# Transformer trunk with NSA and MoBA attention, adaptive modulation and feed-forward layers

A Trainium2 kernel in Tile, and a series of changes to it. Each change is traced through the code, then its result is given.

The kernel runs `L` layers, each with a mixing sublayer (`nsa` and `moba` attention over two token tiles of 128 rows) and a feed-forward sublayer, both driven by shift, scale and gate columns computed from `c`. A `Program` records every operation with the values it reads and writes, its possible engines and its cost, and places the values on slots. Weights and activations are split into `hi` and `lo` parts, so that matmuls into the eight PSUM banks keep precision. Eighteen `big` cells are shared by many arenas, each arena listing the slots it may use. Tile orders the emitted instructions through the tiles they touch.

## The inputs

The reference program's inputs, by name, type and shape:

~~~text
x: float32 [1, 256, 1024]
c: float32 [1, 1024]
positions: int32 [1, 256]
w_ada: float32 [2, 1024, 6144]
b_ada: float32 [2, 6144]
norm_mix: float32 [2, 1024]
norm_ffn: float32 [2, 1024]
w_in: float32 [2, 1024, 4888]
nsa_q_gain: float32 [2, 64]
nsa_k_gain: float32 [2, 64]
nsa_cmp_pe: float32 [2, 32, 64]
nsa_cmp_k_w1: float32 [2, 2048, 128]
nsa_cmp_k_w2: float32 [2, 128, 64]
nsa_cmp_v_w1: float32 [2, 2048, 128]
nsa_cmp_v_w2: float32 [2, 128, 64]
moba_q_gain: float32 [2, 64]
moba_k_gain: float32 [2, 64]
w_up_nsa: float32 [2, 512, 1024]
w_up_moba: float32 [2, 512, 1024]
w_out: float32 [2, 1024, 1024]
w_ffn_in: float32 [2, 1024, 5632]
w_ffn_out: float32 [2, 2816, 1024]
~~~

## The kernel

This version passes the check below. Parts that the changes do not touch are left out, as marked.

~~~python
import random
from collections import deque
import concourse.bass as bass
import concourse.tile as tile
from concourse import mybir
from concourse.masks import make_identity
F32 = mybir.dt.float32
F32R = mybir.dt.float32r
BF16 = mybir.dt.bfloat16
I32 = mybir.dt.int32
AF = mybir.ActivationFunctionType
ALU = mybir.AluOpType
AX = mybir.AxisListType
PSUM = bass.MemoryType.PSUM
P = 128
NEG = -1e30
EPS = 1e-6
INV_FREQ = [
    1.0, 0.7498942017555237, 0.5623413324356079, 0.4216965138912201, 0.3162277638912201,
    0.23713736236095428, 0.17782793939113617, 0.1333521455526352, 0.10000000149011612,
    0.07498941570520401, 0.05623412877321243, 0.04216964915394783, 0.03162277862429619,
    0.0237137358635664, 0.017782794311642647, 0.01333521492779255, 0.009999999776482582,
# ... lines 23 to 27 left out
TWO_PI = 6.283185307179586
# ... lines 29 to 33 left out
    def __init__(self):
        self.busy, self.free_at = False, 0.0
class Slot:
    def __init__(self, ap, cells, fresh=None, spare=False):
        self.ap, self.cells, self.fresh, self.spare = ap, cells, fresh, spare
class Kind:
    def __init__(self, slots, psum=False, inturn=False):
        self.slots, self.queue, self.psum, self.inturn = slots, deque(), psum, inturn
class Val:
    def __init__(self, kind, view, name, dt):
        self.kind, self.view, self.slot, self.name, self.dt = kind, view, kind.slots[0], name, dt
        self.hist, self.ops, self.left, self.end, self.placed = [], 0, 0, 0.0, False
# ... lines 46 to 55 left out
    def __init__(self):
        self.before, self.ops = {}, []
class Ref:
    def __init__(self, val, fn, part=None):
        self.val, self.fn, self.part = val, fn, part
    def ap(self):
        return self.fn(self.val.base())
# ... lines 63 to 65 left out
    def __getitem__(self, i):
        return self._do(lambda a: a[i])
    def rearrange(self, *s, **k):
        return self._do(lambda a: a.rearrange(*s, **k))
    def bitcast(self, dt):
        return self._do(lambda a: a.bitcast(dt))
    def to_broadcast(self, s):
        return self._do(lambda a: a.to_broadcast(s))
    def of(self, part):
        return self if part is None else Ref(self.val, self.fn, (self.part or ()) + (part,))
def AP(x):
    return x.ap() if isinstance(x, Ref) else x
# ... lines 78 to 90 left out
    def rank(self, e):
        return self.level + self.boost + (FIRST if self.first and e != "PE" else 0.0)
FIRST = 1000.0
OVER = {"PE": 0.0, "DVE": 0.08, "ACT": 0.1, "POOL": 0.0, "SP": 0.0, "Q": 0.0}
LAT = {"PE": 0.24, "DVE": 0.09, "ACT": 0.09, "POOL": 0.2, "SP": 0.0, "Q": 0.0}
TABLES = ((AF.Exp, AF.Tanh), (AF.Sin,), (AF.Silu, AF.Sin, AF.Tanh), (AF.Ln,))
SETS = {"exp_and_others": (AF.Exp, AF.Tanh), "silu_and_others": (AF.Silu, AF.Sin, AF.Tanh),
        "natural_log_exp_and_others": (AF.Ln, AF.Exp)}
SIZE = {F32: 4, F32R: 4, BF16: 2, I32: 4}
class Program:
    WAIT = 0.5
    FILL, IDLE, ZERO = 1.4, 1.0, 0.23
    COLD = 5.4
    ROUNDS, RUNS, WEIGHT, FADE, START = 60, 8, 2.0, 0.95, 15.0
    RATE, REST = 350e3, 2.2
    TURN, SLACK, TALL = 0.15, 0.0, 0.05
    FLAT, STICK = (P, P), 20.0
    filler, zeros = None, None
    BIAS = {"DVE": 0.8, "POOL": 0.5}
# ... lines 110 to 112 left out
    def slots(self, kind, aps, cells=None, psum=False):
        self.kinds[kind] = Kind([Slot(a, cells[i] if cells else [Cell()]) for i, a in enumerate(aps)], psum)
    def val(self, kind, view=lambda a: a, dt=None, spare=False):
        k = self.kinds[kind]
        v = Val(k, view, kind, dt)
        v.spare = spare
        k.queue.append(v)
        self.allvals.append(v)
        return Ref(v, lambda a: a)
# ... lines 122 to 149 left out
    def ahead(self, on=True):
        prog = self
        class Ahead:
            def __enter__(self):
                self.was, prog.first = prog.first, prog.first or on
            def __exit__(self, *a):
                prog.first = self.was
        return Ahead()
# ... lines 158 to 170 left out
    def burst(self):
        prog = self
        class Burst:
            def __enter__(self):
                prog.open = Op(len(prog.ops), {"PE": (0.0, [])}, prog.key)
                prog.ops.append(prog.open)
                prog.open.stage, prog.open.boost = prog.stage, prog.boost
            def __exit__(self, *a):
                prog.open = None
        return Burst()
# ... lines 181 to 382 left out
    def turn(self, a, b):
        return self.TURN + (self.TALL if b[0] < P <= b[1] else 0.0)
# ... lines 385 to 491 left out
class Engines:
    def __init__(self, prog):
        self.p, self.nc = prog, prog.nc
        self.table, self.funcs = None, []
    def raw(self, eng, cost, fn, reads, writes):
        self.p.op({eng: (cost, [fn])}, reads, writes)
    @staticmethod
    def _psum(*rs):
        return any(isinstance(r, Ref) and r.val.kind.psum for r in rs)
    def _vec(self, engs, n, two, fn, reads, writes, psum=False, extra=0.0):
        alts = {}
        for e in engs:
            if e == "DVE":
                per = n if (two or psum) else n / 2
                alts[e] = (0.155 + per / 960 + extra, [lambda: fn(self.nc.vector)])
            else:
                alts[e] = (0.5 + n * (2.7e-3 if two else 2.0e-3) + extra, [lambda: fn(self.nc.gpsimd)])
        self.p.op(alts, reads, writes)
    def tt(self, out, a, b, op, engs=("DVE",), late=(), extra=0.0):
        self._vec(engs, cols(out), True, lambda v: v.tensor_tensor(AP(out), AP(a), AP(b), op=op),
                  [a, b, *late], [out], extra=extra)
    def stt(self, out, a, s, b, op0, op1, accum=None):
        kw = {} if accum is None else {"accum_out": accum}
        n = cols(out)
        self._vec(("DVE",), n, True,
                  lambda v: v.scalar_tensor_tensor(AP(out), AP(a), AP(s), AP(b), op0=op0, op1=op1,
                                                   **{k: AP(x) for k, x in kw.items()}),
                  [a, s, b], [out] + list(kw.values()))
    def ttr(self, out, a, b, op0, op1, init, accum, scale=1.0):
        self._vec(("DVE",), cols(out), True,
                  lambda v: v.tensor_tensor_reduce(AP(out), AP(a), AP(b), AP(scale), AP(init), op0, op1, AP(accum)),
                  [a, b, init, scale], [out, accum])
    def ts(self, out, a, s1, s2, op0, op1=None, engs=("DVE",)):
        kw = {} if op1 is None else {"op1": op1}
        self._vec(engs, cols(out), False,
                  lambda v: v.tensor_scalar(AP(out), AP(a), AP(s1), AP(s2), op0=op0, **kw),
                  [a, s1, s2], [out], psum=self._psum(a),
                  extra=0.12 if self._psum(a) and isinstance(s1, Ref) else 0.0)
    def copy(self, out, a, engs=("DVE",)):
        self._vec(engs, cols(out), False, lambda v: v.tensor_copy(AP(out), AP(a)), [a], [out], psum=self._psum(a))
    def reduce(self, out, a, op, negate=False):
        kw = {"negate": True} if negate else {}
        self._vec(("DVE",), cols(a), True, lambda v: v.tensor_reduce(AP(out), AP(a), op=op, axis=AX.X, **kw),
                  [a], [out])
    def recip(self, out, a):
        self._vec(("DVE",), cols(out), True, lambda v: v.reciprocal(AP(out), AP(a)), [a], [out])
    def act(self, out, a, func, scale=None, bias=None, accum=None, late=()):
        kw, reads = {}, [a]
        c = (0.17 if self._psum(a) else 0.215) + cols(out) / 1200
        if scale is not None:
            kw["scale"] = scale
            reads.append(scale)
            c += 0.08 if isinstance(scale, Ref) else 0.0
        if bias is not None:
            kw["bias"] = bias
            reads.append(bias)
            c += 0.08
        writes = [out]
        if accum is not None:
            kw["accum_out"] = accum
            writes.append(accum)
            c += 0.1
        op = self.p.op({"ACT": (c, [lambda: self.nc.scalar.activation(AP(out), AP(a), func,
                                                                      **{k: AP(x) for k, x in kw.items()})])},
                       reads + list(late), writes)
        if any(func in x for x in TABLES):
            op.func = func
            if self.table is not None and func in self.table.loads:
                op.preds[self.table.no] = self.table
            self.funcs.append(op)
# ... lines 562 to 572 left out
    def mm(self, out, lhsT, rhs, start, stop, cost=None):
        if cost is None:
            n = cols(rhs)
            full = str(AP(lhsT).dtype) == str(F32)
            cost = (4 * n / 2400 + 0.006) if full else n / 2400 + 0.0135
        op = self.p.op({"PE": (cost, [lambda: self.nc.tensor.matmul(AP(out), AP(lhsT), AP(rhs), start=start,
                                                                    stop=stop)])}, [lhsT, rhs], [out])
        self.formed(op, AP(lhsT).shape[0], AP(out).shape[0])
# ... lines 581 to 597 left out
    def tr(self, out, a, ident):
        op = self.p.op({"PE": (0.109, [lambda: self.nc.tensor.transpose(AP(out), AP(a), AP(ident))])}, [a, ident], [out])
        self.formed(op, AP(a).shape[0], P)
    def dma(self, out, src, q="SP", least=60000):
        o = AP(out)
        n = SIZE[o.dtype]
        for d in o.shape:
            n *= d
        n = max(n, least)
        eng = {"SP": self.nc.sync, "ACT": self.nc.scalar}[q]
        return self.p.op({q: (0.43 if q == "SP" else 0.15, [lambda: eng.dma_start(AP(out), AP(src))])},
                         [src], [out], nbytes=n)
WHOLE = (0, 3)
WHOLE_UNITS = set()
UPS_WHOLE = (False, False)
HALVED = 1
AHEAD = (1, 1, 0)
SPILL = [("kb",), ("kb",)]
SPILL_FIRST = True
ADA_PACE = [(1.5, 1.5, 1.0), (0.7, 0.7, 0.3)]
LEAD_KEY = 3.0
HBOOST = (20.0, 20.0)
HALF_BOOST = 20.0
BOOST = {"nsa": (40.0, 30.0), "moba": (10.0, 0.0)}
OUT_TURNS = [(0, 0, 0), (1, 0, 0), (0, 0, 1), (0, 1, 0), (1, 1, 0), (1, 0, 1), (0, 1, 1), (1, 1, 1)]
FFN_TURNS = [(c, k, t) for t in range(2) for c, k in ((0, 0), (1, 0), (0, 1), (1, 1))]
def trunk_kernel(tc, pools, A):
    nc = tc.nc
    cp, ps, dr = pools
    L = A["w_in"].shape[0]
    D = A["x"].shape[-1]
    S = A["x"].shape[-2]
    DH = 64
    NT = S // P
    KD = D // P
    DFF = A["w_ffn_out"].shape[1]
    KF = DFF // P
    x_in = A["x"].rearrange("b s d -> (b s) d")
    out = A["out"].rearrange("b s d -> (b s) d")
    R = Program(nc)
    E_ = Engines(R)
    tt, stt, ttr, ts, act, evac, mm, tr, dma = (E_.tt, E_.stt, E_.ttr, E_.ts, E_.act, E_.evac, E_.mm, E_.tr, E_.dma)
    def tiles(kind, n, shape, dt=F32):
        R.slots(kind, [cp.tile(list(shape), dt, name=f"{kind}{i}", tag=f"{kind}{i}") for i in range(n)])
    def const(name, shape, dt=F32):
        tiles(name, 1, shape, dt)
        return R.val(name)
    banks = [ps.tile([P, 512], F32, name=f"bank{i}", tag=f"bank{i}") for i in range(8)]
# ... lines 646 to 649 left out
    NB = 18
    big = [Cell() for _ in range(NB)]
    first = cp.tile([P, 2048], F32, name="big0_", tag="big0")
    def arena(kind, ids, spare=(), inturn=False):
        def fresh(i):
            return lambda dt: cp.tile([P, 2048], dt, name=f"{kind}{i}", tag=f"big{i}")
        R.kinds[kind] = Kind([Slot(first, [big[i]], fresh(i), i in spare) for i in ids], inturn=inturn)
    arena("raw", (0, 1, 2, 11), (11,))
    arena("lraw", (0, 1, 2, 17))
    arena("hi", (3, 4, 5, 15, 12), (15, 12))
    arena("lo", (6, 7, 8, 16, 13), (16, 13))
    arena("hp", (9, 10))
    arena("hd", (11,))
    arena("sa", (12, 13, 14, 15, 16))
    for kind in ("e", "kk", "qq", "ve", "tg"):
        arena(kind, (12, 13, 14, 15, 16), inturn=True)
    arena("yy", (17, 11, 12, 13, 14), inturn=True)
    arena("mT", (9, 10))
    arena("aT", (15, 16, 12, 13, 14, 11), inturn=True)
    tiles("aw", 3, [P, 1024])
    tiles("gbc", 1, [P, 1024])
    tiles("grow", 1, [8, P])
    R.slots("gd", [dr.tile([8, P], F32, name="gd0", tag="gd0")])
    tiles("tmp", 6, [P, 512])
    tiles("at", 3, [P, 512])
    tiles("pt", 3, [P, 512])
    tiles("vsw", 2, [P, 256])
    tiles("gates", 2, [P, 24])
    tiles("w2", 2, [P, DH])
    tiles("pcT", 2, [P, 256])
    def temp(n=512):
        return R.val("tmp", lambda a: a[:, :n])
    def small(n, tag, bufs=4):
        if tag not in R.kinds:
            tiles(tag, bufs, [P, n])
        return R.val(tag)
    def v3(t, b):
        return t.rearrange("p (a b) -> p a b", b=b)
    ident = const("ident", [P, P])
    identb = const("identb", [P, P], BF16)
    sel = const("sel", [P, 60])
    tiles("ccol", 2, [P, KD])
    mhalf = const("mhalf", [P, 1])
    crow = const("crow", [P, D])
    x = [const(f"x{t}", [P, D]) for t in range(NT)]
    NV = 2 * L * KD + L * 6 * KD + L * 16
    vecs = const("vecs", [P, NV + 35])
    rows = const("rows", [P, 256 * L])
    posi = vecs.of("pos")[:, NV:NV + 3].bitcast(I32)
    inv = vecs.of("inv")[:, NV + 3:NV + 35]
    gvec = [rows.of("g")[:, 256 * l:256 * (l + 1)] for l in range(L)]
    normT = vecs.of("norm")[:, :2 * L * KD].rearrange("p (a l k) -> p a l k", a=2, l=L)
    bT = vecs.of("b")[:, 2 * L * KD:8 * L * KD].rearrange("p (l s k) -> p l s k", l=L, s=6)
    peT = vecs.of("pe")[:, 8 * L * KD:NV].rearrange("p (l j) -> p l j", l=L)
    sincos = const("sincos", [P, 2, 3, 32])
    nsin = const("nsin", [P, 3, 2, 32])
    maskf = const("maskf", [P, 2 * P])
    zb = R.zeros = const("zb", [P, P], BF16)
    maskc = const("maskc", [P, NT, 256], BF16)
    rowv = const("rowv", [P, 1])
    hk = const("hk", [P, 64])
    hv = const("hv", [P, 128])
    kbd_tok = const("kbd_tok", [64, 128])
    vbd = [const(f"vbd{u}", [P, 128]) for u in range(2)]
    kbd = const("kbd", [P, 64])
    def pool_memset(v, val, eng="POOL"):
        e = {"POOL": nc.gpsimd, "DVE": nc.vector}[eng]
        E_.raw(eng, 0.2, lambda: e.memset(AP(v), val), [], [v])
    ada, mods = {}, {}
    def ada_tiles(l):
        if l not in ada:
            r, mod = {}, {}
            for nm, kind in (("m", 0), ("f", 3)):
                v = const(f"mod_{nm}{l}", [P, 2, KD])
                mod[kind] = v
                r["sh_" + nm] = v[:, 0]
                r["A_" + nm] = v[:, 1]
            ada[l], mods[l] = r, mod
        return mods[l], ada[l]
    def ada_dot(w, l, kind, k, col):
        by = normT[:, kind // 3, l, k:k + 1] if kind in (1, 4) else 0.5
        ttr(w, w, crow, ALU.mult, ALU.add, bT[:, l, kind, k:k + 1], col, by)
    def ada_ready():
        ts(normT, normT, 0.5, None, ALU.mult)
        for a, kind in enumerate((1, 4)):
            b, nv = bT[:, :, kind], normT[:, a]
            stt(b, b, 1.0, nv, ALU.add, ALU.mult)
            ts(b, b, 2.0, None, ALU.mult)
    def ada_rows(l, kind, k, col):
        aw = R.val("aw")
        dma(aw, A["w_ada"][l, kind * D + k * P:kind * D + (k + 1) * P]).paced = True
        ada_dot(aw, l, kind, k, col)
    def ada_all():
        for l, nm in ((0, "g_m"), (0, "f"), (0, "g_f"), (1, "m"), (1, "g_m"), (1, "f"), (1, "g_f")):
            mod, _ = ada_tiles(l)
            if nm in ("m", "f"):
                kind = {"m": 0, "f": 3}[nm]
                for k in range(KD):
                    for j in range(2):
                        ada_rows(l, kind + j, k, mod[kind].of((j, k))[:, j, k:k + 1])
                        if (k, j) == (KD - 1, 1):
                            ada[l][nm + "_done"] = True
                        yield
                continue
            kind = {"g_m": 2, "g_f": 5}[nm]
            gcol = small(KD, "gcol", 2)
            for k in range(KD):
                ada_rows(l, kind, k, gcol.of(k)[:, k:k + 1])
                if k == KD - 1:
                    ada[l][nm + "_col"] = gcol
                yield
    ada_it = ada_all()
    ada_due = [0.0]
    def modulation(l, nm):
        while nm + "_done" not in ada.get(l, {}):
            next(ada_it)
        return ada[l]["A_" + nm], ada[l]["sh_" + nm]
    def gate(l, nm):
        while nm + "_col" not in ada.get(l, {}):
            next(ada_it)
        gcol = ada[l][nm + "_col"]
        row, gd, bt = R.val("grow"), R.val("gd"), R.val("t")
        was, R.boost = R.boost, 300.0
        tr(bt[:KD, :P], gcol, ident)
        evac(row, bt[:KD, :P])
        dma(gd, row, least=0).loose = True
        g = ada[l][nm] = R.val("gbc")
        dma(g, gd.rearrange("k p -> (k p)")[None, :].to_broadcast([P, D]), least=0).loose = True
# ... lines 778 to 783 left out
    PACE = [0.0]
    class Unit:
        whole = None
    def split_unit(raw, kt, n, spare=False):
        w = kt * n
        u = Unit()
# ... lines 790 to 812 left out
    def mm3(o, xs, wh, wl, first):
# ... lines 814 to 816 left out
        E_.term(o, xl, wh, False)
    def part(o, xs, u, k0, first):
        for k in range(u.kt):
            if u.whole is not None:
                E_.term(o[:, :u.n], xs[k0 + k][2], u.whole[:, k], first and k == 0)
                continue
            mm3(o[:, :u.n], xs[k0 + k], u.hi[:, k], u.lo[:, k], first and k == 0)
    def split_into(hi, lo, src, scale=None):
        if scale is None:
            act(hi, src, AF.Copy)
            tt(lo, src, hi.bitcast(F32), ALU.subtract)
        else:
            act(hi, src, AF.Copy, scale=scale)
            stt(lo, src, scale, hi.bitcast(F32), ALU.mult, ALU.subtract)
        return [(hi[:, j * P:(j + 1) * P], lo[:, j * P:(j + 1) * P]) for j in range(4)]
    def quarter(v, i, *path):
        for p_ in path:
            v = v.of(p_)
        return v[:, i * 512:(i + 1) * 512]
    def rstd_of(ss, n, mul, add, tag):
        r = small(n, tag)
        ts(r, ss, mul, add, ALU.mult, ALU.add)
        mh = mhalf.to_broadcast([P, n])
        E_.raw("POOL", 0.5 + 0.22 * n, lambda: nc.gpsimd.tensor_tensor(AP(r), AP(r), AP(mh), op=ALU.pow), [r, mhalf], [r])
        return r
    def h_rstd(t, log):
        xr = [temp(), temp()]
        s2 = small(2, "ssx2")
        b, r = small(1, "ssx"), small(1, "rx")
        for i in range(2):
            xi, si, xo = x[t].of(i)[:, i * 512:(i + 1) * 512], s2.of(i)[:, i:i + 1], xr[i]
            R.op({"ACT": (0.84, [(lambda o, a, b: lambda: nc.scalar.activation(AP(o), AP(a), AF.Square, accum_out=AP(b)))
                                 (xo, xi, si)]),
                  "DVE": (0.77, [(lambda o, a, b: lambda: nc.vector.scalar_tensor_tensor(
                      AP(o), AP(a), 1.0, AP(a), op0=ALU.mult, op1=ALU.mult, accum_out=AP(b)))(xo, xi, si)])},
                 [xi], [xo, si])
            if i == 0:
                ts(b, si, 1.0 / D, EPS, ALU.mult, ALU.add)
        s1 = s2.of(1)[:, 1:2]
        if log:
            act(r, s1, AF.Ln, scale=1.0 / D, bias=b)
            act(r, r, AF.Exp, scale=-0.5)
        else:
            ts(r, s1, 1.0 / D, b, ALU.mult, ALU.add)
            E_.raw("POOL", 0.75, lambda: nc.gpsimd.tensor_tensor(AP(r), AP(r), AP(mhalf), op=ALU.pow), [r, mhalf], [r])
        return xr, r
    def table_soon(name):
        R.boost = 1000.0
        E_.preload(name)
        R.boost = 0.0
    def h_norm(t, log=True):
        xr, r = h_rstd(t, log)
        for i in range(2):
            xi, xo = x[t].of(i)[:, i * 512:(i + 1) * 512], xr[i]
            R.op({"ACT": (0.72, [(lambda o, a: lambda: nc.scalar.activation(AP(o), AP(a), AF.Copy, scale=AP(r)))(xo, xi)]),
                  "DVE": (0.45, [(lambda o, a: lambda: nc.vector.tensor_scalar(AP(o), AP(a), AP(r), None, op0=ALU.mult))
                                 (xo, xi)])}, [xi, r], [xo])
        return xr
    def trans4(src):
        b = R.val("t")
        with R.burst():
            for k in range(4):
                tr(b[:, k * P:(k + 1) * P], src[:, k * P:(k + 1) * P], ident)
        return b
    def h_chain(t, Am, SHm):
        with R.ahead():
            R.boost = HBOOST[t]
            r = h_chain_(t, Am, SHm)
            R.boost = 0.0
            return r
    def h_chain_(t, Am, SHm):
        R.stage = R.stage[:1] + "h"
        xr = h_norm(t)
        res = []
        hv_ = R.val("hp", dt=F32R)
        for half in range(2):
            R.boost = HBOOST[t] + (0.0 if half else HALF_BOOST)
            b = trans4(xr[half])
            h = temp()
            hi, lo = quarter(hv_, 2 * half, half, 0), quarter(hv_, 2 * half + 1, half, 1)
            if half == 0 and t == 0:
                for k in range(4):
                    R.boost = HBOOST[t] + HALF_BOOST * (1 - k / 4)
                    cs_ = slice(k * P, (k + 1) * P)
                    d, u, v, i = (a.of(k)[:, cs_] for a in (h, hi, lo, b))
                    act(u, i, AF.Identity, scale=Am[:, k:k + 1], bias=SHm[:, k:k + 1])
                    ts(d, i, Am[:, k:k + 1], SHm[:, k:k + 1], ALU.mult, ALU.add)
                    tt(v, d, u.bitcast(F32), ALU.subtract)
                    res.append((u, v))
                continue
            for k in range(4):
                kk = half * 4 + k
                o, i = h.of(k)[:, k * P:(k + 1) * P], b[:, k * P:(k + 1) * P]
                if half:
                    act(o, i, AF.Identity, scale=Am[:, kk:kk + 1], bias=SHm[:, kk:kk + 1])
                else:
                    ts(o, i, Am[:, kk:kk + 1], SHm[:, kk:kk + 1], ALU.mult, ALU.add)
            res += split_into(hi, lo, h)
        return res
    CT, ST = {}, {}
    for t in range(3):
        tiles(f"ct{t}", 1, [P, 4 if t < 2 else 1, DH])
        tiles(f"st{t}", 1, [P, 4 if t < 2 else 1, DH])
    def rope_tables(l, gt, late=()):
        G = gt.rearrange("p (a d) -> p a d", d=DH)
        for t in range(3):
            np_, gs_ = (P, slice(0, 4)) if t < 2 else (64, slice(1, 2))
            na = gs_.stop - gs_.start
            ct, st = R.val(f"ct{t}"), R.val(f"st{t}")
            g = G[:np_, gs_]
            g8 = g.rearrange("p a (h d) -> p (a h) d", h=2)
            gs = g.rearrange("p a (h d) -> p a h d", h=2)[:, :, ::-1, :]
            tt(ct[:np_].rearrange("p a (h d) -> p (a h) d", h=2), g8,
               sincos[:np_, 0, t, None, :].to_broadcast([np_, 2 * na, 32]), ALU.mult, engs=("POOL",), late=late)
            tt(st[:np_].rearrange("p a (h d) -> p a h d", h=2), gs,
               nsin[:np_, t, None, :, :].to_broadcast([np_, na, 2, 32]), ALU.mult, engs=("POOL",), late=late)
            CT[t], ST[t] = ct, st
    def rope(src, nh, ci, t, rows=P):
        s3 = src.rearrange("p (h d) -> p h d", d=DH)
        s4 = src.rearrange("p (h two d) -> p h two d", two=2, d=32)
        n = nh * DH
        a, b = temp(n)[:rows], temp(n)[:rows]
        ctb = CT[t][:rows, ci, None, :].to_broadcast([rows, nh, DH])
        stb = ST[t][:rows, ci, None, :].rearrange("p o (two d) -> p o two d", two=2).to_broadcast([rows, nh, 2, 32])
        tt(a.rearrange("p (h d) -> p h d", d=DH), s3, ctb, ALU.mult)
        tt(b.rearrange("p (h two d) -> p h two d", two=2, d=32), s4[:, :, ::-1, :], stb, ALU.mult)
        return a, b
    def sumsq(srcs, n, tag):
# ... lines 945 to 947 left out
        for s, n_ in srcs:
            act(sq.of(o)[:, o:o + n_], s, AF.Square)
            o += n_
        ss = small(n, tag)
        E_.reduce(ss, v3(sq, DH), ALU.add)
        return ss
    def consts():
        pool_memset(zb, 0.0, "DVE")
        E_.raw("POOL", 0.8, lambda: make_identity(nc, AP(ident)), [], [ident])
        E_.copy(identb, ident)
        idv = ident.rearrange("p (v j c i) -> p v j c i", v=2, j=2, c=2)[:, :, :, :, :15]
        tt(sel.rearrange("p (v c i) -> p v c i", v=2, c=2), idv[:, :, 0], idv[:, :, 1], ALU.add)
        pool_memset(mhalf, -0.5, "DVE")
    def masks():
        ji = R.val("at", lambda a: a[:, :P].bitcast(I32))
        jc = R.val("at", lambda a: a.bitcast(I32))
        pool_memset(maskf, 0.0)
        for z in (hk, hv, kbd_tok, *vbd):
            pool_memset(z, 0.0)
        E_.raw("POOL", 0.3, lambda: nc.gpsimd.iota(AP(ji), pattern=[[1, P]], base=0, channel_multiplier=-1), [], [ji])
        ts(maskf[:, P:], ji, 0.0, NEG, ALU.is_gt, ALU.mult)
        E_.raw("POOL", 0.6, lambda: nc.gpsimd.iota(AP(jc).rearrange("p (t h n) -> p t h n", t=NT, h=8),
                                                   pattern=[[-P, NT], [0, 8], [16, 32]], base=31,
                                                   channel_multiplier=-1), [], [jc])
        ts(maskc.rearrange("p t n -> p (t n)"), jc, 0.0, NEG, ALU.is_gt, ALU.mult)
        ts(rowv, ji[:, 0:1], -31.0, None, ALU.is_le)
    def angles():
        tiles("posf", 1, [P, 3])
# ... lines 976 to 981 left out
        MAGIC = 12582912.0
# ... lines 983 to 988 left out
        PIF = 3.1415925
# ... lines 990 to 996 left out
    COLS = [(512, 512), (1024, 280), (0, 512), (1304, 512)]
    NC0 = 1816
    def lead_in(bs, h, W):
# ... lines 1000 to 1034 left out
        for q in range(4):
# ... lines 1036 to 1041 left out
            xT[q] = R.val("pt" if q < 3 else "tmp")
            act(xT[q], b, AF.Copy)
        ada_ready()
        R.first = False
        R.key = 4.0
        angles()
        rope_tables(0, gvec[0])
        R.key = 0.0
        mod = ada_tiles(0)[0][0]
        jt = [(3, 0), (3, 1), (0, 0), (1, 0), (0, 1), (1, 1), (2, 0), (2, 1)]
        for j, t in jt:
            bs[(j, t)] = R.val({0: "acc", 1: "acc" if t == 0 else "y", 2: "s", 3: "t"}[j])
        ds, hiv, lov = R.val("hd"), R.val("hp", dt=F32R), R.val("hp", dt=F32R)
        for k in range(KD):
            if k == 2:
                masks()
            R.key = LEAD_KEY * (KD - k)
            for j in range(2):
                ada_dot((adas[k].of(j) if k < HALVED else adas[k])[:, j * D:(j + 1) * D], 0, j, k, mod.of(k)[:, j, k:k + 1])
            with R.ahead():
                d, hi, lo = (a.of(k)[:, k * 256:(k + 1) * 256] for a in (ds, hiv, lov))
                act(d, xT[k // 2][:, (k % 2) * 256:(k % 2 + 1) * 256], AF.Identity,
                    scale=mod.of(k)[:, 1, k:k + 1], bias=mod.of(k)[:, 0, k:k + 1])
# ... lines 1065 to 1079 left out
    def sublayer_mix(l, h):
        W = A["w_in"][l]
# ... lines 1082 to 1086 left out
        E = [quarter(ev, i, i) for i in range(2)]
        kT3 = quarter(kv_, 0, "T").rearrange("p (b k) -> p b k", b=2)
        kb3 = [quarter(kv_, 1 + i, "b", i).rearrange("p (c k) -> p c k", c=2) for i in range(2)]
        def win(c0, n, kh, spare=False):
            return load_unit(W[kh * 512:(kh + 1) * 512, c0:c0 + n], 4, n, (l, c0, kh) in WHOLE_UNITS, spare)
# ... lines 1092 to 1101 left out
        def post_grpA(t, b1, b2):
            R.stage = f"{l}postA"
            kvd = temp()
            act(kvd.rearrange("p (c u d) -> p c u d", u=2, d=DH),
                v3(b1[:, :256], DH)[:, :, None, :].to_broadcast([P, 4, 2, DH]), AF.Copy)
            ss = sumsq([(b1[:, 256:384], 128), (b2[:, 0:128], 128)], 4, "ss4")
            r = rstd_of(ss, 4, 1.0 / DH, EPS, "r4")
            kk = temp(256)
            for br, src in ((0, b1[:, 256:384]), (1, b2[:, 0:128])):
                a, c = rope(src, 2, 1, t)
                tt(kk.of(br)[:, br * 128:(br + 1) * 128], a, c, ALU.add)
            v = R.val("vsw").rearrange("p (b c) -> p b c", b=2)
            act(v.of(0)[:, 0], b1[:, 384:512], AF.Copy)
            act(v.of(1)[:, 1], b2[:, 128:256], AF.Copy)
            vsw[t] = v
            g = R.val("gates")
            act(g, b2[:, 256:280], AF.Tanh, scale=0.5)
            ts(g, g, 0.5, 0.5, ALU.mult, ALU.add)
            if t == 0:
                g0 = g.rearrange("p (h c) -> p h c", c=3)[:, :, 0]
                ts(g0, g0, rowv, None, ALU.mult)
            gates[t] = g
            bt = trans4(kvd)
            for i in range(2):
                for par in range(2):
                    pr = slice(par * 64, par * 64 + 64)
                    src = bt[pr].rearrange("p (c i j r) -> p c i j r", c=4, i=8, r=2)[:, :, :, :, par]
                    dst = E[i].of((t, par))[pr].rearrange("p (c u) -> p c u", c=4)[:, :, t * 64:(t + 1) * 64] \
                        .rearrange("p c (i j) -> p c i j", j=8)
                    pe = peT[pr, l, None, None, i * 8:(i + 1) * 8].to_broadcast([64, 4, 8, 8])
                    tt(dst, src, pe, ALU.add, extra=0.08)
            tt(v3(kk, DH), v3(kk, DH), r[:, :, None].to_broadcast([P, 4, DH]), ALU.mult)
            bt = R.val("t")
            with R.burst():
# ... lines 1136 to 1198 left out
            for t in range(NT):
                post(t, bs[t])
        def mlp():
            R.stage = f"{l}mlp"
            w1, w2 = [], []
            for nm in "kv":
                raw = R.val("raw")
                dma(raw, A[f"nsa_cmp_{nm}_w1"][l])
                w1.append(raw.rearrange("p (j h) -> p j h", h=128))
                w = R.val("w2")
                dma(w, A[f"nsa_cmp_{nm}_w2"][l])
                w2.append(w)
            b = R.val("y")
            with R.burst():
# ... lines 1213 to 1221 left out
            s = R.val("at")[:, :P]
            act(s, b[:, :P], AF.Copy)
            o = b[:, P:P + 60]
            mm(o, s, sel, True, True)
            hx, h2 = small(60, "hx", 1), small(60, "h2", 1)
            act(hx, o, AF.Copy)
            act(h2, o, AF.Square)
            ts(h2, h2, 0.044715, 1.0, ALU.mult, ALU.add)
            tt(h2, h2, hx, ALU.mult)
            act(h2, h2, AF.Tanh, scale=0.7978845608028654)
            stt(h2, h2, 1.0, hx, ALU.add, ALU.mult)
            h4 = h2.rearrange("p (a g i) -> p a g i", a=2, g=2)
            ts(hk.rearrange("p (g i) -> p g i", g=2)[:, :, :15], h4[:, 0], 0.5, None, ALU.mult)
            for u in range(2):
                ts(hv.rearrange("p (u g i) -> p u g i", u=2, g=2)[:, u, :, :15], h4[:, 1], 0.5, None, ALU.mult)
            b2 = b[:, 192:320]
            with R.burst():
                mm(b2[:64, :64], hk, w2[0], True, True)
                mm(b2[:, 64:], hv, w2[1], True, True)
            sq, ss, r = small(64, "sqc", 1), small(1, "ssc", 1), small(1, "rc", 1)
            act(sq[:64], b2[:64, :64], AF.Square, accum=ss[:64])
            ts(r[:64], ss[:64], 1.0 / DH, EPS, ALU.mult, ALU.add)
            E_.raw("POOL", 1.5, lambda: nc.gpsimd.tensor_tensor(AP(r)[:64], AP(r)[:64], AP(mhalf)[:64], op=ALU.pow),
                   [r, mhalf], [r])
            a, c = rope(b2[:64, :64], 1, 0, 2, rows=64)
            for g in range(2):
                pr = slice(g * 32, g * 32 + 32)
                tt(a[pr], a[pr], c[pr], ALU.add)
                ts(kbd_tok[pr, g * 64:(g + 1) * 64], a[pr], r[pr], None, ALU.mult)
            for u in range(2):
                for g in range(2):
                    pr = slice(u * 64 + g * 32, u * 64 + g * 32 + 32)
                    act(vbd[u][pr, g * 64:(g + 1) * 64], b2[pr, 64:], AF.Copy)
            bt = R.val("t")
            tr(bt[:, :64], kbd_tok, ident[:64, :64])
            act(kbd, bt[:, :64], AF.Copy)
        prs = [slice(0, 64), slice(64, 128)]
        def softmax_T(s, t, nh, rq_small, cols_, gate):
            nk = (t + 1) * P
# ... lines 1261 to 1324 left out
        def nsa(t):
            R.stage = f"{l}nsa{t}"
            nk = (t + 1) * P
            q = v3(qaT[t], P)
            rq = rqa[t]
            rqv = rq.rearrange("p (g c) -> p g c", g=2)
            gv = gates[t].rearrange("p (g c b) -> p g c b", g=2, b=3)
            npair = 2 - t
            nh = 2 * npair
            y = None
            pcT = nsa_cmp(t)
            for p0 in range(0, 4, npair):
                s = [R.val("s") for _ in range(2)]
                with R.burst():
                    for c in range(npair):
                        for g in range(2):
                            mm(s[g][:, c * 2 * nk:(c + 1) * 2 * nk], q[prs[g], p0 + c], kT3[prs[g], :, :nk], True, True,
                               cost=4 * nk / 2400 + 0.03)
                pts = {}
                for g in range(2):
                    def rbc(nb, mx):
                        stt(pb(nb), pb(mx), -1.0, rqv[:, g, p0:p0 + npair, None].to_broadcast([P, npair, 2]),
                            ALU.mult, ALU.mult)
                    def gate(ri):
                        tt(pb(ri), pb(ri), gv[:, g, p0:p0 + npair, 1:3], ALU.mult)
                    cols_ = [rq[:, g * 4 + p0 + i // 2:g * 4 + p0 + i // 2 + 1] for i in range(nh)]
                    pts[g] = softmax_T(s[g], t, nh, rbc, cols_, gate)
                if y is None:
                    y = R.val("y")
                    mm(v3(y, P), identb, zb[:, None, :].to_broadcast([P, 4, P]), True, False)
                keys = [(br, k) for br in range(2) for k in range(t + 1)]
                with R.burst():
                    for i, (br, k) in enumerate(keys):
                        for g in range(2):
                            pr = prs[g]
                            pv = pts[g].rearrange("p (c b k n) -> p c b k n", c=npair, b=2, n=P)
                            mm(y[pr, p0 * P:(p0 + npair) * P], vsw[k][:, br, pr], pv[:, :, br, k], False, False,
                               cost=npair * 0.107 + 0.015)
            R.key = BOOST["nsa"][t]
            with R.burst():
                R.key = 0.0
                for p in range(4):
                    mm(y[:, p * P:(p + 1) * P], vbd[p % 2], pcT[:, (p // 2) * P:(p // 2 + 1) * P], False, p == 3)
            yaT[t] = y_pieces(t, y)
        def moba(t):
            R.stage = f"{l}moba{t}"
            nk = (t + 1) * P
            q = v3(qbT[t], P)
            rq = rqb[t]
            npair = 4 if t == 0 else 2
            rqv = rq.rearrange("p (c g) -> p g c", g=2)
            y = None
            for p0 in range(0, 4, npair):
                s = [R.val("s") for _ in range(2)]
                with R.burst():
                    for i in range(npair):
                        for g in range(2):
                            mm(s[g][:, i * nk:(i + 1) * nk], q[prs[g], p0 + i], kb3[(p0 + i) // 2][prs[g], (p0 + i) % 2, :nk], True, True,
                               cost=2 * nk / 2400 + 0.03)
                pts = {}
                for g in range(2):
                    def rbc(nb, mx):
                        stt(nb, mx, -1.0, rqv[:, g, p0:p0 + npair], ALU.mult, ALU.mult)
                    cols_ = [rq[:, 2 * (p0 + i) + g:2 * (p0 + i) + g + 1] for i in range(npair)]
                    pts[g] = softmax_T(s[g], t, npair, rbc, cols_, None)
                if y is None:
                    y = R.val("y")
                with R.burst():
                    for p in range(p0, p0 + npair):
                        for k in range(t + 1):
                            for g in range(2):
                                hh = 2 * p + g
                                c = (p - p0) * (t + 1) + k
                                mm(y[prs[g], p * P:(p + 1) * P], vb[k][:, hh * 64:(hh + 1) * 64],
                                   pts[g][:, c * P:(c + 1) * P], k == 0, k == t, cost=0.12)
            R.key = BOOST["moba"][t]
            ybT[t] = y_pieces(2 + t, y)
            R.key = 0.0
        SP = {"qa": [(kv_, 3), (ev, 2)], "qb": [(ev, 2), (ev, 3)], "kb": [(vv, 2), (vv, 3)]}
# ... lines 1404 to 1416 left out
        else:
# ... lines 1418 to 1427 left out
            for t in range(NT):
                post_grpA(t, b1[t], b2[t])
            dense(0, 512, spilled(post_qa, SP["qa"]) if "qa" in SPILL[l] else post_qa)
        PACE[0] = ADA_PACE[l][0]
# ... lines 1432 to 1434 left out
        dense(1816, 512, spilled(post_kb, SP["kb"]) if "kb" in SPILL[l] else post_kb)
        dense(2328, 512, post_vb)
        for t in range(NT):
            nsa(t)
        for t in range(NT):
            moba(t)
        for c in range(4):
            if c == 2:
                PACE[0] = ADA_PACE[l][1]
            dense(2840 + c * 512, 512, mk_gbr(c))
        mT = [[], []]
        mv = [R.val("mT", dt=F32R) for _ in range(NT)]
        R.stage = f"{l}ups"
        gate(l, "g_m")
        for c in range(2):
            cs_ = slice(c * 512, (c + 1) * 512)
            bs = {}
            for w, ys in (("w_up_nsa", yaT), ("w_up_moba", ybT)):
                u = load_unit(A[w][l][:, cs_], 4, 512, UPS_WHOLE[l])
                for t in range(NT):
                    b = bs[(w, t)] = R.val("acc")
                    part(b, ys[t], u, 0, True)
            for t in range(NT):
                m1, m2 = temp(), temp()
                stt(m1, tg[(c, t)], 1.0, bs[("w_up_nsa", t)], ALU.add, ALU.mult)
                stt(m2, tg[(2 + c, t)], 1.0, bs[("w_up_moba", t)], ALU.add, ALU.mult)
                tt(m1, m1, m2, ALU.add)
                mT[t] += split_into(quarter(mv[t], 2 * c, c, 0), quarter(mv[t], 2 * c + 1, c, 1), trans4(m1), 0.5)
        WO = A["w_out"][l]
        R.stage = f"{l}wout"
        hf = [None, None]
        us = {}
        bs = {(c, t): R.val("n") for t in range(NT) for c in range(2)}
        for kh in range(2):
            for c in range(2):
                us[(c, kh)] = load_unit(WO[kh * 512:(kh + 1) * 512, c * 512:(c + 1) * 512], 4, 512, spare=True)
        table_soon("natural_log_exp_and_others")
        for c, kh, t in OUT_TURNS:
            part(bs[(c, t)], mT[t], us[(c, kh)], 4 * kh, kh == 0)
        for t in range(NT):
            for c in range(2):
                resid(l, t, c, bs[(c, t)], ada[l]["g_m"])
            hf[t] = h_chain(t, *modulation(l, "f"))
        return hf
    def resid(l, t, c, b, g, e0=0, e1=512):
        cs_ = slice(c * 512 + e0, c * 512 + e1)
        r = temp(e1 - e0)
        R.boost = HBOOST[t] if l < L - 1 or g is ada[l]["g_m"] else 0.0
# ... lines 1483 to 1489 left out
    def sublayer_ffn(l, h):
        W = A["w_ffn_in"][l]
# ... lines 1492 to 1542 left out
        WO = A["w_ffn_out"][l]
# ... lines 1544 to 1587 left out
_INS = ["x", "c", "w_in",
        "nsa_cmp_k_w1", "nsa_cmp_k_w2", "nsa_cmp_v_w1", "nsa_cmp_v_w2",
        "w_up_moba", "w_out", "w_ffn_in", "w_ffn_out"]
def kernel(**inputs):
# ... lines 1592 to 1596 left out
    L, D = inputs["norm_mix"].shape
    def turned(a):
        return np.asarray(a).reshape(-1, P).T
# ... lines 1600 to 1618 left out
    for name, a in host.items():
        a = np.ascontiguousarray(a)
        arrays["in_" + name] = a
        aps[name] = nc.dram_tensor("in_" + name, a.shape, mybir.dt.from_np(a.dtype), kind="ExternalInput").ap()
    shape = tuple(inputs["x"].shape)
    aps["out"] = nc.dram_tensor("out_0", shape, F32, kind="ExternalOutput").ap()
    with tile.TileContext(nc) as tc:
        with tc.tile_pool(name="cp", bufs=1) as cp, tc.tile_pool(name="ps", bufs=1, space=PSUM) as ps, \
                tc.tile_pool(name="dr", bufs=1, space=bass.MemoryType.DRAM) as dr:
# ... lines 1628 to 1631 left out
~~~

## The check

Each version is built for the chip and then run in the instruction-level simulator with its race detector on. The run must end, and the outputs must be finite and agree with the reference within bounds. A version can fail by a data race (a PSUM bank conflict among them), a semaphore race, a deadlock, NaN or inf, wrong values, a read of memory that it has not written, or a refusal by the build. The simulator fills memory that was never written with NaN and refuses most reads of bytes that still belong to an earlier tile. Tile gives a tile its slot at its first write; tiles of one tag take their slots in the order in which the code first writes them, while other ready work may be reordered; a deadlock over slots is found when the kernel is built.

## Change 1, to the kernel above

~~~diff
--- before.py
+++ after.py
@@ -663,6 +663,7 @@
     arena("sa", (12, 13, 14, 15, 16))
     for kind in ("e", "kk", "qq", "ve", "tg"):
         arena(kind, (12, 13, 14, 15, 16), inturn=True)
+    arena("mw", (11, 17))
     arena("yy", (17, 11, 12, 13, 14), inturn=True)
     arena("mT", (9, 10))
     arena("aT", (15, 16, 12, 13, 14, 11), inturn=True)
@@ -689,7 +690,7 @@
     identb = const("identb", [P, P], BF16)
     sel = const("sel", [P, 60])
     tiles("ccol", 2, [P, KD])
-    mhalf = const("mhalf", [P, 1])
+    mhalf, eps1, eps64 = (const(n, [P, 1]) for n in ("mhalf", "eps1", "eps64"))
     crow = const("crow", [P, D])
     x = [const(f"x{t}", [P, D]) for t in range(NT)]
     NV = 2 * L * KD + L * 6 * KD + L * 16
@@ -726,9 +727,17 @@
                 r["A_" + nm] = v[:, 1]
             ada[l], mods[l] = r, mod
         return mods[l], ada[l]
+    def ada_sum(w, col):
+        stt(w, w, 0.5, crow, ALU.mult, ALU.mult, accum=col)
+    def ada_mod(l, k0):
+        v = mods[l][k0]
+        stt(v[:, 1], v[:, 1], 2.0, normT[:, k0 // 3, l], ALU.mult, ALU.mult)
+        tt(v, v, bT[:, l, k0:k0 + 2], ALU.add)
     def ada_dot(w, l, kind, k, col):
         by = normT[:, kind // 3, l, k:k + 1] if kind in (1, 4) else 0.5
-        ttr(w, w, crow, ALU.mult, ALU.add, bT[:, l, kind, k:k + 1], col, by)
+        E_._vec(("DVE",), 1024, True, lambda v: v.tensor_tensor_reduce(
+            AP(w), AP(w), AP(crow), AP(by), AP(bT)[:, l, kind, k:k + 1], ALU.mult, ALU.add, AP(col)),
+                [w, crow, by, bT], [w, col], extra=0.06 if kind in (1, 4) else 0.0)
     def ada_ready():
         ts(normT, normT, 0.5, None, ALU.mult)
         for a, kind in enumerate((1, 4)):
@@ -738,7 +747,7 @@
     def ada_rows(l, kind, k, col):
         aw = R.val("aw")
         dma(aw, A["w_ada"][l, kind * D + k * P:kind * D + (k + 1) * P]).paced = True
-        ada_dot(aw, l, kind, k, col)
+        ada_sum(aw, col)
     def ada_all():
         for l, nm in ((0, "g_m"), (0, "f"), (0, "g_f"), (1, "m"), (1, "g_m"), (1, "f"), (1, "g_f")):
             mod, _ = ada_tiles(l)
@@ -748,6 +757,7 @@
                     for j in range(2):
                         ada_rows(l, kind + j, k, mod[kind].of((j, k))[:, j, k:k + 1])
                         if (k, j) == (KD - 1, 1):
+                            ada_mod(l, kind)
                             ada[l][nm + "_done"] = True
                         yield
                 continue
@@ -756,6 +766,7 @@
             for k in range(KD):
                 ada_rows(l, kind, k, gcol.of(k)[:, k:k + 1])
                 if k == KD - 1:
+                    tt(gcol, gcol, bT[:, l, kind], ALU.add)
                     ada[l][nm + "_col"] = gcol
                 yield
     ada_it = ada_all()
@@ -833,11 +844,12 @@
         for p_ in path:
             v = v.of(p_)
         return v[:, i * 512:(i + 1) * 512]
+    def rsqrt(r, ss, mul, add, rows=P):
+        act(r[:rows], ss[:rows], AF.Ln, scale=mul, bias={EPS: eps1, DH * EPS: eps64}[add][:rows])
+        act(r[:rows], r[:rows], AF.Exp, scale=-0.5)
     def rstd_of(ss, n, mul, add, tag):
         r = small(n, tag)
-        ts(r, ss, mul, add, ALU.mult, ALU.add)
-        mh = mhalf.to_broadcast([P, n])
-        E_.raw("POOL", 0.5 + 0.22 * n, lambda: nc.gpsimd.tensor_tensor(AP(r), AP(r), AP(mh), op=ALU.pow), [r, mhalf], [r])
+        rsqrt(r, ss, mul, add)
         return r
     def h_rstd(t, log):
         xr = [temp(), temp()]
@@ -957,7 +969,8 @@
         E_.copy(identb, ident)
         idv = ident.rearrange("p (v j c i) -> p v j c i", v=2, j=2, c=2)[:, :, :, :, :15]
         tt(sel.rearrange("p (v c i) -> p v c i", v=2, c=2), idv[:, :, 0], idv[:, :, 1], ALU.add)
-        pool_memset(mhalf, -0.5, "DVE")
+        for v, c in ((mhalf, -0.5), (eps1, EPS), (eps64, DH * EPS)):
+            pool_memset(v, c, "DVE")
     def masks():
         ji = R.val("at", lambda a: a[:, :P].bitcast(I32))
         jc = R.val("at", lambda a: a.bitcast(I32))
@@ -1045,6 +1058,7 @@
         R.first = False
         R.key = 4.0
         angles()
+        table_soon("natural_log_exp_and_others")
         rope_tables(0, gvec[0])
         R.key = 0.0
         mod = ada_tiles(0)[0][0]
@@ -1115,8 +1129,10 @@
             act(v.of(1)[:, 1], b2[:, 128:256], AF.Copy)
             vsw[t] = v
             g = R.val("gates")
-            act(g, b2[:, 256:280], AF.Tanh, scale=0.5)
-            ts(g, g, 0.5, 0.5, ALU.mult, ALU.add)
+            ts(g, b2[:, 256:280], -80.0, None, ALU.max)
+            act(g, g, AF.Exp, scale=-1.0)
+            ts(g, g, 1.0, None, ALU.add)
+            E_.recip(g, g)
             if t == 0:
                 g0 = g.rearrange("p (h c) -> p h c", c=3)[:, :, 0]
                 ts(g0, g0, rowv, None, ALU.mult)
@@ -1240,9 +1256,7 @@
                 mm(b2[:, 64:], hv, w2[1], True, True)
             sq, ss, r = small(64, "sqc", 1), small(1, "ssc", 1), small(1, "rc", 1)
             act(sq[:64], b2[:64, :64], AF.Square, accum=ss[:64])
-            ts(r[:64], ss[:64], 1.0 / DH, EPS, ALU.mult, ALU.add)
-            E_.raw("POOL", 1.5, lambda: nc.gpsimd.tensor_tensor(AP(r)[:64], AP(r)[:64], AP(mhalf)[:64], op=ALU.pow),
-                   [r, mhalf], [r])
+            rsqrt(r, ss, 1.0 / DH, EPS, 64)
             a, c = rope(b2[:64, :64], 1, 0, 2, rows=64)
             for g in range(2):
                 pr = slice(g * 32, g * 32 + 32)
@@ -1438,6 +1452,7 @@
             nsa(t)
         for t in range(NT):
             moba(t)
+        table_soon("exp_and_others")
         for c in range(4):
             if c == 2:
                 PACE[0] = ADA_PACE[l][1]
~~~

The change sums the `ada_rows` dot products with `ada_sum` and applies norm and bias afterwards, replaces the POOL power in `rstd_of` and `mlp` by Ln and Exp, and computes `gates` from Exp and a reciprocal. Two things are to be checked: whether each `mod_f`, `mod_m` and `gcol` column takes its scale and `bT` exactly once, and whether `rsqrt` reads initialised `eps1` and `eps64` holding the right constant.

After `ada_ready`, `normT` holds n/2 for norm weight n, and `bT` of kinds 1 and 4 holds (1+b)·n. `ada_sum` leaves S, half the dot product, in a column. At `(k, j) == (KD - 1, 1)` all 2·KD columns are recorded and `ada_mod(l, kind)` runs once. The scale half becomes S·2·(n/2) = n·S, and one `tt` adds `bT[:, l, k0:k0 + 2]`, giving S+b and n·(1+S+b). It names the whole value `v`, so it overlaps every column written through `.of((j, k))`. For a gate, the `tt` on `gcol` runs once, at `k == KD - 1`. Every column takes its terms exactly once.

`consts` now loops over `mhalf`, `eps1` and `eps64`, writing -0.5, `EPS` and `DH * EPS`. `rsqrt` picks the tile by the value `add`, and `act` appends `bias` to `reads`, so the memset is a dependency of the Ln. Exp of -0.5 times that Ln is the power -1/2. In `gates` the floor of -80 keeps Exp at or below about 5.5e34, so 1/(1+exp(-x)) is a finite sigmoid.

Verdict: it passes the check.

Result: the version passed the check.

## Change 2, on top of change 1

This one passes the check and is taken as given; some later changes start from it.

~~~diff
--- before.py
+++ after.py
@@ -1218,8 +1218,8 @@
             R.stage = f"{l}mlp"
             w1, w2 = [], []
             for nm in "kv":
-                raw = R.val("raw")
-                dma(raw, A[f"nsa_cmp_{nm}_w1"][l])
+                raw = R.val("mw")
+                dma(raw, A[f"nsa_cmp_{nm}_w1"][l]).paced = True
                 w1.append(raw.rearrange("p (j h) -> p j h", h=128))
                 w = R.val("w2")
                 dma(w, A[f"nsa_cmp_{nm}_w2"][l])
@@ -1241,15 +1241,17 @@
             mm(o, s, sel, True, True)
             hx, h2 = small(60, "hx", 1), small(60, "h2", 1)
             act(hx, o, AF.Copy)
-            act(h2, o, AF.Square)
-            ts(h2, h2, 0.044715, 1.0, ALU.mult, ALU.add)
-            tt(h2, h2, hx, ALU.mult)
-            act(h2, h2, AF.Tanh, scale=0.7978845608028654)
-            stt(h2, h2, 1.0, hx, ALU.add, ALU.mult)
+            act(h2, o, AF.Square, scale=0.044715 ** 0.5)
+            ts(h2, h2, 4.4715, 1.0, ALU.min, ALU.add)
+            stt(h2, hx, 10.0, h2, ALU.min, ALU.mult)
+            act(h2, h2, AF.Exp, scale=2 * 0.7978845608028654)
+            ts(h2, h2, 1.0, None, ALU.add)
+            E_.recip(h2, h2)
+            stt(h2, h2, 1.0, hx, ALU.subtract, ALU.mult)
             h4 = h2.rearrange("p (a g i) -> p a g i", a=2, g=2)
-            ts(hk.rearrange("p (g i) -> p g i", g=2)[:, :, :15], h4[:, 0], 0.5, None, ALU.mult)
+            ts(hk.rearrange("p (g i) -> p g i", g=2)[:, :, :15], h4[:, 0], -1.0, None, ALU.mult)
             for u in range(2):
-                ts(hv.rearrange("p (u g i) -> p u g i", u=2, g=2)[:, u, :, :15], h4[:, 1], 0.5, None, ALU.mult)
+                ts(hv.rearrange("p (u g i) -> p u g i", u=2, g=2)[:, u, :, :15], h4[:, 1], -1.0, None, ALU.mult)
             b2 = b[:, 192:320]
             with R.burst():
                 mm(b2[:64, :64], hk, w2[0], True, True)
~~~

## Change 3, on top of change 2

~~~diff
--- before.py
+++ after.py
@@ -747,7 +747,7 @@
     def ada_rows(l, kind, k, col):
         aw = R.val("aw")
         dma(aw, A["w_ada"][l, kind * D + k * P:kind * D + (k + 1) * P]).paced = True
-        ada_sum(aw, col)
+        ada_dot(aw, l, kind, k, col)
     def ada_all():
         for l, nm in ((0, "g_m"), (0, "f"), (0, "g_f"), (1, "m"), (1, "g_m"), (1, "f"), (1, "g_f")):
             mod, _ = ada_tiles(l)
~~~

The change makes `ada_rows` call `ada_dot` in place of `ada_sum`, leaving `ada_all` as it is. Two things are to be checked: whether each `gcol` column has `bT` added exactly once before `gate` reads it, and whether each shift and scale column of `mods` has its `normT` factor and `bT` applied exactly once after both `ada_dot` and `ada_mod`.

For kinds 2 and 5, `ada_dot` uses `by = 0.5` and starts its sum from `bT[:, l, kind, k:k + 1]`. Writing S for half the dot product and b for the bias, each `gcol` column is S+b when `ada_rows` returns. At `k == KD - 1` the line `tt(gcol, gcol, bT[:, l, kind], ALU.add)` still runs over all KD columns, leaving S+2b. `gate` transposes this and broadcasts it as the residual gate.

For the shift, `ada_dot` leaves S+b and the `tt` of `ada_mod` makes it S+2b. For the scale, `normT` holds n/2 and `bT` holds (1+b)·n after `ada_ready`, so `ada_dot` alone gives n·(1+S+b), the complete scale. `ada_mod` multiplies by 2·(n/2) = n and adds `bT` again: n²·(1+S+b) + n·(1+b). With n = 1 and S = b = 0 that is 2 where 1 is due. `modulation` hands these columns to `h_chain` as `Am` and `SHm`, so those normalised activations are mis-scaled and the outputs are wrong.

Verdict: it gives wrong values.

Result: the version gave wrong values.

~~~text
output 0 (1, 256, 1024): relative error 5.212e+01 (under 2e-2 is asked for); farthest at (0, 102, 818): -6790.4697265625 for -134.64022827148438
~~~

## Change 4, to the kernel above

~~~diff
--- before.py
+++ after.py
@@ -689,7 +689,7 @@
     identb = const("identb", [P, P], BF16)
     sel = const("sel", [P, 60])
     tiles("ccol", 2, [P, KD])
-    mhalf = const("mhalf", [P, 1])
+    mhalf, eps1, eps64 = (const(n, [P, 1]) for n in ("mhalf", "eps1", "eps64"))
     crow = const("crow", [P, D])
     x = [const(f"x{t}", [P, D]) for t in range(NT)]
     NV = 2 * L * KD + L * 6 * KD + L * 16
@@ -726,9 +726,17 @@
                 r["A_" + nm] = v[:, 1]
             ada[l], mods[l] = r, mod
         return mods[l], ada[l]
+    def ada_sum(w, col):
+        stt(w, w, 0.5, crow, ALU.mult, ALU.mult, accum=col)
+    def ada_mod(l, k0):
+        v = mods[l][k0]
+        stt(v[:, 1], v[:, 1], 2.0, normT[:, k0 // 3, l], ALU.mult, ALU.mult)
+        tt(v, v, bT[:, l, k0:k0 + 2], ALU.add)
     def ada_dot(w, l, kind, k, col):
         by = normT[:, kind // 3, l, k:k + 1] if kind in (1, 4) else 0.5
-        ttr(w, w, crow, ALU.mult, ALU.add, bT[:, l, kind, k:k + 1], col, by)
+        E_._vec(("DVE",), 1024, True, lambda v: v.tensor_tensor_reduce(
+            AP(w), AP(w), AP(crow), AP(by), AP(bT)[:, l, kind, k:k + 1], ALU.mult, ALU.add, AP(col)),
+                [w, crow, by, bT], [w, col], extra=0.06 if kind in (1, 4) else 0.0)
     def ada_ready():
         ts(normT, normT, 0.5, None, ALU.mult)
         for a, kind in enumerate((1, 4)):
@@ -738,7 +746,7 @@
     def ada_rows(l, kind, k, col):
         aw = R.val("aw")
         dma(aw, A["w_ada"][l, kind * D + k * P:kind * D + (k + 1) * P]).paced = True
-        ada_dot(aw, l, kind, k, col)
+        ada_sum(aw, col)
     def ada_all():
         for l, nm in ((0, "g_m"), (0, "f"), (0, "g_f"), (1, "m"), (1, "g_m"), (1, "f"), (1, "g_f")):
             mod, _ = ada_tiles(l)
~~~

The change adds the constants `eps1` and `eps64` and the functions `ada_sum` and `ada_mod`, restates `ada_dot` with `bT` as a whole operand, and makes `ada_rows` call `ada_sum`. Two things are to be checked: whether the columns that `ada_rows` fills receive their `normT` factor and `bT` before `modulation` and `gate` hand them on, and whether no instruction reads `eps1` or `eps64` unwritten.

`ada_rows` now ends in `ada_sum(aw, col)`, whose `stt` stores S, half the product of a weight row with `crow`. The diff defines `ada_mod` but calls it nowhere, and the unchanged lines of `ada_all` go straight from `ada_rows` to setting `_done` or `_col`. The replaced call supplied the rest: `ada_dot` starts from `bT` and scales by `normT` for kinds 1 and 4.

So a shift is S in place of S+b, a gate is S in place of S+b, and a scale is S in place of n·(1+S+b). With n = 1 and S = b = 0 the scale is 0 where 1 is due, and the normalised signal vanishes. `modulation` returns these columns as `A_f`, `A_m` and the shifts, and `gate` broadcasts `gcol`. Only layer 0's first modulation, which `lead_in` fills with `ada_dot`, is complete.

`eps1` and `eps64` are new names from `const`, and no line of the diff reads them, while `rstd_of` keeps `mhalf`. Unwritten memory is not met; the outputs are wrong through the incomplete columns.

Verdict: it gives wrong values.

Result: the version gave wrong values.

~~~text
output 0 (1, 256, 1024): relative error 9.827e-01 (under 2e-2 is asked for); farthest at (0, 102, 818): -1.5292696952819824 for -134.64022827148438
~~~

## Change 5, on top of change 2

~~~diff
--- before.py
+++ after.py
@@ -1129,10 +1129,8 @@
             act(v.of(1)[:, 1], b2[:, 128:256], AF.Copy)
             vsw[t] = v
             g = R.val("gates")
-            ts(g, b2[:, 256:280], -80.0, None, ALU.max)
-            act(g, g, AF.Exp, scale=-1.0)
-            ts(g, g, 1.0, None, ALU.add)
-            E_.recip(g, g)
+            act(g, b2[:, 256:280], AF.Tanh, scale=0.5)
+            ts(g, g, 0.5, 0.5, ALU.mult, ALU.add)
             if t == 0:
                 g0 = g.rearrange("p (h c) -> p h c", c=3)[:, :, 0]
                 ts(g0, g0, rowv, None, ALU.mult)
~~~

The change computes `gates` in `post_grpA` from a Tanh of half the input, scaled and shifted by one half, instead of a clamp, Exp, addition and reciprocal. Two things are to be checked: whether the Tanh runs with a table set that holds it although `natural_log_exp_and_others` was preloaded, and whether the new expression gives the same `gates` before `rowv` is applied.

`act` records each function call as an ACT operation, and `SETS` lists Tanh under `exp_and_others` and `silu_and_others` but not under `natural_log_exp_and_others`, which `table_soon` requests in `lead_in`. That request does not bind later functions to its set: the first kernel makes the same request in `sublayer_mix`, computes layer 1's `gates` with Tanh later, and passes. The page "ScalarE: Activation LUTs" of the Trainium skill says that a compiler pass places a load before every activation needing one, so the Tanh finds its set and the Ln and Exp that follow get theirs back. The price is table switches of about 2.7 µs each, not a different value.

`act(g, b2[:, 256:280], AF.Tanh, scale=0.5)` writes tanh(x/2) into all 24 columns of `g`. The following `ts` multiplies by 0.5 and adds 0.5, and 0.5·tanh(x/2) + 0.5 equals 1/(1+exp(-x)) for every x. Tanh stays between -1 and 1, so no floor is needed. The `t == 0` branch reads `g` after this and multiplies the first of each head's three columns by `rowv`, exactly as the version it starts from did. `gates` is unchanged in meaning.

Verdict: it passes the check.

Result: the version passed the check.

## Change 6, on top of change 1

~~~diff
--- before.py
+++ after.py
@@ -747,7 +747,7 @@
     def ada_rows(l, kind, k, col):
         aw = R.val("aw")
         dma(aw, A["w_ada"][l, kind * D + k * P:kind * D + (k + 1) * P]).paced = True
-        ada_sum(aw, col)
+        ada_dot(aw, l, kind, k, col)
     def ada_all():
         for l, nm in ((0, "g_m"), (0, "f"), (0, "g_f"), (1, "m"), (1, "g_m"), (1, "f"), (1, "g_f")):
             mod, _ = ada_tiles(l)
@@ -1129,10 +1129,8 @@
             act(v.of(1)[:, 1], b2[:, 128:256], AF.Copy)
             vsw[t] = v
             g = R.val("gates")
-            ts(g, b2[:, 256:280], -80.0, None, ALU.max)
-            act(g, g, AF.Exp, scale=-1.0)
-            ts(g, g, 1.0, None, ALU.add)
-            E_.recip(g, g)
+            act(g, b2[:, 256:280], AF.Tanh, scale=0.5)
+            ts(g, g, 0.5, 0.5, ALU.mult, ALU.add)
             if t == 0:
                 g0 = g.rearrange("p (h c) -> p h c", c=3)[:, :, 0]
                 ts(g0, g0, rowv, None, ALU.mult)
~~~

The change makes `ada_rows` call `ada_dot` instead of `ada_sum` and computes `gates` from Tanh instead of Exp and a reciprocal. Two things are to be checked: whether the `mods` and `gcol` columns take `normT` and `bT` exactly once across `ada_dot` and the steps in `ada_all`, and whether the Tanh form of `gates` gives the same sigmoid under an activation table that holds Tanh.

`ada_dot` already completes a column: its reduction starts from `bT[:, l, kind, k:k + 1]`, and for kinds 1 and 4 its factor is `normT`, which is n/2 after `ada_ready`. With S as half the dot product, it leaves S+b in a shift or gate and n·(1+S+b) in a scale. `ada_all` keeps `ada_mod(l, kind)` and `tt(gcol, gcol, bT[:, l, kind], ALU.add)` behind it. A gate becomes S+2b and a shift S+2b. A scale is multiplied by 2·(n/2) and receives (1+b)·n once more, giving n²·(1+S+b) + n·(1+b).

At n = 2 and S = b = 0 the scale is 6 where 2 is due. `modulation` passes it to `h_chain` as `Am`, and `gate` passes the doubled bias to the residuals, so errors enter each later sublayer.

The Tanh form does no harm: 0.5·tanh(x/2) + 0.5 is the same sigmoid. The Trainium skill, page "ScalarE: Activation LUTs", says that the compiler inserts the table load an activation needs. The modulation columns alone make the outputs wrong.

Verdict: it gives wrong values.

Result: the version gave wrong values.

~~~text
output 0 (1, 256, 1024): relative error 5.212e+01 (under 2e-2 is asked for); farthest at (0, 102, 818): -6790.46826171875 for -134.64022827148438
~~~

## Change 7, on top of change 2

~~~diff
--- before.py
+++ after.py
@@ -747,7 +747,7 @@
     def ada_rows(l, kind, k, col):
         aw = R.val("aw")
         dma(aw, A["w_ada"][l, kind * D + k * P:kind * D + (k + 1) * P]).paced = True
-        ada_sum(aw, col)
+        ada_dot(aw, l, kind, k, col)
     def ada_all():
         for l, nm in ((0, "g_m"), (0, "f"), (0, "g_f"), (1, "m"), (1, "g_m"), (1, "f"), (1, "g_f")):
             mod, _ = ada_tiles(l)
@@ -757,7 +757,6 @@
                     for j in range(2):
                         ada_rows(l, kind + j, k, mod[kind].of((j, k))[:, j, k:k + 1])
                         if (k, j) == (KD - 1, 1):
-                            ada_mod(l, kind)
                             ada[l][nm + "_done"] = True
                         yield
                 continue
@@ -766,7 +765,6 @@
             for k in range(KD):
                 ada_rows(l, kind, k, gcol.of(k)[:, k:k + 1])
                 if k == KD - 1:
-                    tt(gcol, gcol, bT[:, l, kind], ALU.add)
                     ada[l][nm + "_col"] = gcol
                 yield
     ada_it = ada_all()
@@ -1258,7 +1256,9 @@
                 mm(b2[:, 64:], hv, w2[1], True, True)
             sq, ss, r = small(64, "sqc", 1), small(1, "ssc", 1), small(1, "rc", 1)
             act(sq[:64], b2[:64, :64], AF.Square, accum=ss[:64])
-            rsqrt(r, ss, 1.0 / DH, EPS, 64)
+            ts(r[:64], ss[:64], 1.0 / DH, EPS, ALU.mult, ALU.add)
+            E_.raw("POOL", 1.5, lambda: nc.gpsimd.tensor_tensor(AP(r)[:64], AP(r)[:64], AP(mhalf)[:64], op=ALU.pow),
+                   [r, mhalf], [r])
             a, c = rope(b2[:64, :64], 1, 0, 2, rows=64)
             for g in range(2):
                 pr = slice(g * 32, g * 32 + 32)
@@ -1454,7 +1454,6 @@
             nsa(t)
         for t in range(NT):
             moba(t)
-        table_soon("exp_and_others")
         for c in range(4):
             if c == 2:
                 PACE[0] = ADA_PACE[l][1]
~~~

The change makes `ada_rows` call `ada_dot`, removes the `ada_mod` call and the `gcol` addition from `ada_all`, returns the `mlp` root to POOL, and drops the `exp_and_others` preload. Two things are to be checked: whether `ada_dot` alone leaves every `mods` and `gcol` column complete, with `normT` and `bT` counted once, and whether activations after `moba` get a table set that holds their function.

`ada_dot` reduces w·crow with factor 0.5, or with `normT` for kinds 1 and 4, and starts from the column's own `bT` entry. `ada_ready` has made `normT` n/2 and `bT` of kinds 1 and 4 (1+b)·n. With S as half the dot product, shifts and gates come out as S+b and scales as n·S + n·(1+b). Both later additions are deleted from `ada_all`, so `normT` and `bT` enter once, and `_done` or `_col` is set only after the last column is recorded.

In `mlp`, `ts` writes rows 0 to 63 of `r`, and the POOL power reads `r` with `mhalf`, which `consts` sets to -0.5. Both list `r`, so the power follows, and later readers take `r[pr]` inside those 64 rows.

The removed `table_soon("exp_and_others")` asked for a set early. The page "ScalarE: Activation LUTs" of the Trainium skill says that a compiler pass puts a load before each activation needing one, so functions after `moba` still find their table.

Verdict: it passes the check.

Result: the version passed the check.
